# A change to a kernel

A Trainium2 kernel in raw Bass. Each change is traced through the code before it is run; then its result is given, and at the end why.

## The inputs

From the reference program:

~~~python
D_MODEL = 1024
BATCH = 1
SEQ = 256
DEPTH = 1
N_META = 16
EPS = 1e-6
MLA_HEADS = 8
Q_LORA = 384
KV_LORA = 256
QK_NOPE = 64
QK_ROPE = 32
V_DIM = 64
ROPE_BASE = 10000.0
Q_BLOCK = 128
LRU_WIDTH = D_MODEL
LRU_BLOCKS = 8
LRU_BW = LRU_WIDTH // LRU_BLOCKS
CONV_WIDTH = 4
LRU_C = 8.0
N_EXPERTS = 32
TOP_K = 4
D_FF = D_MODEL
SWIGLU_ALPHA = 1.702
SWIGLU_LIMIT = 7.0
EXPERT_BLOCK = 128
OFF_CQ = 0
OFF_CKV = OFF_CQ + Q_LORA
OFF_KR = OFF_CKV + KV_LORA
OFF_RX = OFF_KR + QK_ROPE
OFF_RG = OFF_RX + LRU_WIDTH
OFF_GATE = OFF_RG + LRU_WIDTH
D_IN = OFF_GATE + 2 * D_MODEL
kernel_name = 'hybrid_mla_rglru_moe_meta'
_drawn_inputs = setup_inputs
def setup_inputs(seed: int = 0) -> dict:
    key = jax.random.key(seed)
    ks = jax.random.split(key, 32)
    f32 = jnp.float32
    def nrm(k, shape, scale):
        return jax.random.normal(k, shape, f32) * scale
    def gain(k, shape):
        return 1.0 + 0.01 * jax.random.normal(k, shape, f32)
    L = DEPTH
    a0 = jax.random.uniform(ks[13], (L, LRU_WIDTH), f32, 0.9, 0.999)
    return {
        'x': nrm(ks[0], (BATCH, SEQ, D_MODEL), 1.0),
        'meta_tokens': nrm(ks[1], (N_META, D_MODEL), 1.0),
        'norm_mix_g': gain(ks[2], (L, D_MODEL)),
        'w_in': nrm(ks[3], (L, D_MODEL, D_IN), D_MODEL ** -0.5),
        'b_gate': nrm(ks[4], (L, 2 * D_MODEL), 0.02),
        'q_norm_g': gain(ks[5], (L, Q_LORA)),
        'w_uq': nrm(ks[6], (L, Q_LORA, MLA_HEADS * (QK_NOPE + QK_ROPE)), Q_LORA ** -0.5),
        'kv_norm_g': gain(ks[7], (L, KV_LORA)),
        'w_ukv': nrm(ks[8], (L, KV_LORA, MLA_HEADS * (QK_NOPE + V_DIM)), KV_LORA ** -0.5),
        'w_ao': nrm(ks[9], (L, MLA_HEADS * V_DIM, D_MODEL), (MLA_HEADS * V_DIM) ** -0.5),
        'conv_w': nrm(ks[10], (L, CONV_WIDTH, LRU_WIDTH), CONV_WIDTH ** -0.5),
        'conv_b': nrm(ks[11], (L, LRU_WIDTH), 0.02),
        'w_rg_a': nrm(ks[12], (L, LRU_BLOCKS, LRU_BW, LRU_BW), LRU_BW ** -0.5),
        'b_rg_a': nrm(ks[14], (L, LRU_WIDTH), 0.02),
        'w_rg_x': nrm(ks[15], (L, LRU_BLOCKS, LRU_BW, LRU_BW), LRU_BW ** -0.5),
        'b_rg_x': nrm(ks[16], (L, LRU_WIDTH), 0.02),
        'rg_lambda': jnp.log(a0) - jnp.log1p(-a0),
        'w_ro': nrm(ks[17], (L, LRU_WIDTH, D_MODEL), LRU_WIDTH ** -0.5),
        'w_out': nrm(ks[18], (L, D_MODEL, D_MODEL), D_MODEL ** -0.5),
        'norm_ffn_g': gain(ks[19], (L, D_MODEL)),
        'w_router': nrm(ks[20], (L, D_MODEL, N_EXPERTS), D_MODEL ** -0.5),
        'b_router': nrm(ks[21], (L, N_EXPERTS), 0.01),
        'w_up': nrm(ks[22], (L, N_EXPERTS, D_MODEL, 2 * D_FF), D_MODEL ** -0.5),
        'b_up': nrm(ks[23], (L, N_EXPERTS, 2 * D_FF), 0.02),
        'w_down': nrm(ks[24], (L, N_EXPERTS, D_FF, D_MODEL), D_FF ** -0.5),
        'b_down': nrm(ks[25], (L, N_EXPERTS, D_MODEL), 0.02),
        'norm_final_g': gain(ks[26], (D_MODEL,)),
    }
def setup_inputs(seed=0):
    import zlib
    import numpy as np
    out = dict(_drawn_inputs(seed))
    spreads = {}
    factors = {'b_gate': 3.245,
     'q_norm_g': 4.503,
     'kv_norm_g': 3.686,
     'b_rg_a': 33.802,
     'b_rg_x': 13.977,
     'b_up': 5.218,
     'b_down': 20.99,
     'norm_final_g': 176.431,
     'conv_b': 3.084,
     'norm_ffn_g': 3.097,
     'b_router': 4.33}
    for name, (base, spread) in spreads.items():
        noise = np.random.default_rng([zlib.crc32(name.encode()), seed]).standard_normal(out[name].shape)
        drawn = base * np.exp(spread * noise) if base else spread * noise
        out[name] = __import__('jax').numpy.asarray(drawn.astype(out[name].dtype))
    for name, factor in factors.items():
        out[name] = (out[name] * factor).astype(out[name].dtype)
    return out
~~~

## The kernel

This version passes the check below. Parts that the changes do not touch are left out, as marked.

~~~python
import math
from contextlib import ExitStack
import numpy as np
import concourse.bass as bass
from concourse import mybir
F32 = mybir.dt.float32
I32 = mybir.dt.int32
ALU = mybir.AluOpType
ACT = mybir.ActivationFunctionType
AX_X = mybir.AxisListType.X
P = 128
D = 1024
# ... lines 13 to 23 left out
E = 32
TOP_K = 4
# ... lines 26 to 33 left out
KT = D // P
QT = Q_LORA // P
KVT = KV_LORA // P
TT = SEQ // P
# ... lines 38 to 40 left out
KEYS_AT = (slice(0, KEYS0), slice(KEYS0, KEYS))
# ... lines 42 to 44 left out
SLOT = 2048
CAP = 64
BLOCKS = SEQ // CAP
UNROLL = 4
# ... lines 49 to 56 stand in the diff
            ("conv_b", 8), ("b_rg_a", 8), ("b_rg_x", 8), ("rg_lambda", 8), ("norm_ffn_g", 8)]
VEC_AT = {}
_n = 0
for _name, _rows in VEC_ROWS:
    VEC_AT[_name] = _n
    _n += _rows
NVEC = _n
CA = {}
_n = 0
for _name, _w in (("ones", 128), ("ident", 128), ("mask", 272), ("rot", 32), ("cos", T), ("sin", T), ("head", 2), ("fold", 32)):
# ... lines 67 to 72 stand in the diff
    CB[_name] = (_n, _n + _w)
    _n += _w
# ... lines 75 to 88 left out
    a[:, slice(*CA["fold"])] = np.tile(np.eye(ROPE, dtype=np.float32), (P // ROPE, 1))
# ... lines 90 to 121 left out
def pack_mixer(g):
    packed = np.zeros((M0, P, SLOT), np.float32)
    for n, (kind, a, w) in enumerate(LOADS):
# ... lines 125 to 141 left out
            else:
                flat = m[:, :, a:a + w]
# ... lines 144 to 157 stand in the diff
        SPARE = 32
        work = sb("work", [P, WORK])
        ps = ctx.enter_context(nc.psum_tensor("ps", [P, 8, 512], F32))
        at = [0]
        def view(n, start=None):
            a = at[0] if start is None else start
            if start is None:
                at[0] += n
            assert a + n <= WORK, (a, n)
            return work[:, a:a + n]
# ... lines 168 to 191 left out
        S = view(2 * 2 * KEYS, gel_at + KT * SEQ + 128).rearrange("p (k c t) -> p k c t", k=2, c=2)
# ... lines 193 to 206 left out
        spread = view(P, rg_at + KT * T + T)
# ... lines 208 to 222 stand in the diff
        xeT = view(KT * P, LATE + 4736).rearrange("p (k t) -> p k t", k=KT)
        bias = view(D, LATE + 4736)
        hT = view(KT * P, LATE + 4736).rearrange("p (k t) -> p k t", k=KT)
        actT2 = view(512, LATE + 4736).rearrange("p (j t) -> p j t", j=4)
# ... lines 227 to 233 stand in the diff
        lgs = view(TT * (TOP_K + E), LATE + 6272).rearrange("p (i e) -> p i e", i=TT)
        lg = lgs[:, :, TOP_K:]
# ... lines 236 to 242 stand in the diff
        w12_22 = view(SLOT, SPARE + UNIT + SLOT).rearrange("p (k n) -> p k n", k=4)
        w21_11 = view(SLOT, SPARE + 2 * UNIT).rearrange("p (k n) -> p k n", k=4)
# ... lines 245 to 262 left out
        def quad(j):
# ... lines 264 to 273 stand in the diff
        pick_e = ca[:, late_ca + 656:late_ca + 656 + NCOL]
        flag_i = sb("flag_i", [1, 1], I32)
# ... lines 276 to 280 left out
        RING = [ring_unit(j) for j in range(6)] + [spare_unit(0), spare_unit(1), ring_unit(6), ring_unit(7),
# ... lines 282 to 289 left out
        ident = ca[:, slice(*CA["ident"])]
        ones = ca[:, slice(*CA["ones"])]
# ... lines 292 to 297 left out
        def v(name, i):
            c = VEC_AT[name] + i
            return vec[:, c:c + 1]
# ... lines 301 to 322 left out
        rs2 = col(2)
# ... lines 324 to 326 left out
        cmax = col(2)
# ... lines 328 to 333 left out
        weights_used = sem("weights_used")
        const_in, vec_in_s, x_in_s = (
            sem(n) for n in ("const_in", "vec_in_s", "x_in_s"))
        xT_in_s = [sem(f"xT_in{c}") for c in range(4)]
        head_in = [sem(f"head_in{c}") for c in range(4)]
        moe_in, bdn_in, gfin_in = (
            sem(n) for n in ("moe_in", "bdn_in", "gfin_in"))
        dve_chain = sem("dve_chain")
        softplus_in, sp_exp, hc_ready, consts_set = (
# ... lines 343 to 350 stand in the diff
        lora_std, lora_ready, krot_done, qrot_done, rope_ready = (
            sem(n) for n in ("lora_std", "lora_ready", "krot_done", "qrot_done", "rope_ready"))
# ... lines 353 to 360 left out
        branch_done, branch_read, h_half, h_sumsq = (
            sem(n) for n in ("branch_done", "branch_read", "h_half", "h_sumsq"))
        wsum_ready, msum_ready, product_done = (
# ... lines 364 to 382 stand in the diff
            sem(n) for n in ("lin_ready", "act_ready", "actT_done", "actT_ready", "y_ready"))
        turn2_done, turn2_ready, y2_ready, last_scat = (
            sem(n) for n in ("turn2_done", "turn2_ready", "y2_ready", "last_scat"))
# ... lines 386 to 405 left out
        def _(spe):
# ... lines 407 to 410 left out
            for n, (kind, a, w) in enumerate(LOADS):
# ... lines 412 to 419 left out
                used = load_width(kind, w)
# ... lines 421 to 424 left out
            def fetch(n, c):
                r = UNITS_E * (n % 2) + c
                spe.dma_start(RING[r], w_exp[n, c // 2, :, UNIT * (c % 2):UNIT * (c % 2) + UNIT]).then_inc(unit_loaded[r], 16)
            def fetch_half(n, c, h):
                r = UNITS_E * (n % 2) + c
                a = UNIT * (c % 2) + SLOT * h
# ... lines 431 to 456 stand in the diff
                    else:
                        spe.wait_ge(weights_used, used + SPAN)
# ... lines 459 to 502 left out
        def _(pe):
# ... lines 504 to 795 left out
            def turn_h(i, c):
                pe.wait_ge(h_half, ((2, 1), (3, 4))[i][c])
                for k in range(4 * c, 4 * c + 4):
# ... lines 799 to 815 stand in the diff
            product(4, m11, w12_22).then_inc(product_done, 1)
            pe.wait_ge(recT_read, 2)
            product(5, m22, w21_11).then_inc(product_done, 1)
# ... lines 819 to 832 left out
            product(2, m21_22, w11, 2, 4).then_inc(weights_used, 1)
            pe.wait_ge(msum_ready, 5)
# ... lines 835 to 872 stand in the diff
                    ins = nc.tensor.transpose(ps[:, bank, P * i:P * i + P], gpick[:, i, :], ident)
                return ins
            def scatter(i, rows, turned):
                for c in range(2):
                    ins = nc.tensor.matmul(ps[:, 4 + 2 * i + c, :], turned[CAP * c:CAP * c + CAP, i, :],
# ... lines 878 to 892 stand in the diff
            def turn_act():
# ... lines 894 to 914 left out
            def alone(n):
                landings = 1 if n < 2 else 1 + min(n, 8) // 2 + (n >= E - 2)
                def unit_of(c):
# ... lines 918 to 923 stand in the diff
                def unit_of(c):
# ... lines 925 to 927 left out
            def even(n, unit_of):
                def at_start(k):
# ... lines 930 to 944 left out
            def odd(n, unit_of):
                def between(k):
# ... lines 947 to 962 left out
                pe.wait_ge(xeT_ready, n + 3)
# ... lines 964 to 993 stand in the diff
            up_bias(1)
# ... lines 995 to 1114 left out
        def _(act):
# ... lines 1116 to 1119 left out
            act.wait_ge(softplus_in, 1)
            nc.scalar.activation(sp[:, 0:8], sp[:, 0:8], ACT.Exp, scale=-1.0).then_inc(sp_exp, 1)
# ... lines 1122 to 1128 stand in the diff
            def read(job):
                n = JOB[job]
# ... lines 1131 to 1190 left out
            def attention_exp(s):
# ... lines 1192 to 1194 left out
                for b in range(TT):
                    for c in range(2):
                        j = 4 * (s % 2) + 2 * b + c
                        rows = S[:, s % 2, c, KEYS_AT[b]]
                        ins = nc.scalar.activation(rows, rows, ACT.Exp, bias=nmx[:, j:j + 1], accum_out=sm[:, j:j + 1])
                ins.then_inc(exp_done, 1)
            def moe_loads(job):
                kind, i = job
                if kind == "ga" and i < 4:
# ... lines 1204 to 1210 stand in the diff
                    act.dma_start(brt, b_router[0:1, :].broadcast_to([P, E])).then_inc(moe_in, 16)
                if job == ("ga", 6):
                    act.dma_start(upper, cb_in[:, slice(*CB["upper"])]).then_inc(moe_in, 16)
# ... lines 1214 to 1221 left out
            def decay(p):
# ... lines 1223 to 1225 left out
                for k in range(2):
                    i = 2 * p + k
                    nc.scalar.activation(av[:, k, :], tr[:, k, :], ACT.Exp, bias=hc[:, i:i + 1], scale=hc[:, i:i + 1])
                    nc.scalar.activation(th[:, k, :], tr[:, k, :], ACT.Tanh, bias=nhc[:, i:i + 1],
                                         scale=nhc[:, i:i + 1])
# ... lines 1231 to 1254 left out
            for j in range(4):
# ... lines 1256 to 1290 stand in the diff
                for h in range(2):
# ... lines 1292 to 1308 stand in the diff
                act.wait_ge(glu_ready, n + 1)
                nc.scalar.activation(sg, hg, ACT.Sigmoid, scale=ALPHA).then_inc(sig_done, 1)
# ... lines 1311 to 1315 left out
            def odd(n):
                act.wait_ge(gpickT_done, n + 1)
                read_route(gpickT, 2).then_inc(gpickT_ready, 1)
                act.wait_ge(glu_ready, n + 1)
# ... lines 1320 to 1326 stand in the diff
            even(0)
            act.wait_ge(glu_ready, 2)
            nc.scalar.activation(sg, hg, ACT.Sigmoid, scale=ALPHA).then_inc(sig_done, 1)
            act.wait_ge(gpickT_done, 2)
            read_route(gpickT, 2).then_inc(gpickT_ready, 1)
# ... lines 1332 to 1338 stand in the diff
                for u in range(0, UNROLL, 2):
# ... lines 1340 to 1356 left out
            with act.If(over > 0):
                with act.Fori(0, BLOCKS - 1) as j:
                    with act.Fori(0, E) as e:
# ... lines 1360 to 1367 stand in the diff
                        act.wait_ge(glu_ready, n + 1)
                        nc.scalar.activation(sg, hg, ACT.Sigmoid, scale=ALPHA).then_inc(sig_done, 1)
# ... lines 1370 to 1390 left out
        def _(dve):
            chain = [0]
            def link(ins):
                chain[0] += 1
                ins.then_inc(dve_chain, 1)
                dve.wait_ge(dve_chain, chain[0])
# ... lines 1397 to 1413 left out
            V.tensor_scalar(hbg, vec[:, VEC_AT["b_gate"]:VEC_AT["b_gate"] + 16], 0.5, None, ALU.mult)
# ... lines 1415 to 1679 left out
            for i in range(KT):
# ... lines 1681 to 1687 stand in the diff
            rec_sums()
            dve.wait_ge(recT_read, 2)
# ... lines 1690 to 1694 left out
            dve.wait_ge(recT_read, 4)
# ... lines 1696 to 1704 stand in the diff
                                          ALU.is_equal, ALU.mult)
# ... lines 1706 to 1709 left out
            def logits(i):
# ... lines 1711 to 1737 stand in the diff
            add_half(0, 1, 4, 0.5)
            link(add_half(1, 1, 4, 0.5))
            dve.wait_ge(product_done, 2)
            add_half(0, 0, 5, 0.5)
            link(add_half(1, 0, 5, 0.5))
            dve.wait_ge(product_done, 3)
            add_half(0, 0, 6, 0.5)
            link(add_half(1, 1, 6, 0.5))
# ... lines 1746 to 1752 stand in the diff
            V.tensor_scalar(ss2[:, 0:1], ss2[:, 0:1], 1.0 / D, EPS, ALU.mult, ALU.add).then_inc(h_var, 1)
            dve.wait_ge(h_std, 1)
            link(V.reciprocal(rs2[:, 0:1], rs2[:, 0:1]))
# ... lines 1756 to 1784 stand in the diff
                ins = V.scalar_tensor_tensor(out=posm[:, :, E * j:E * j + w], in0=rank[:, :, 0:w], scalar=1.0,
# ... lines 1786 to 1794 left out
                    ins = V.tensor_scalar(gate[:, i, E * j:E * j + w], lg[:, i, 0:w], esum[:, i:i + 1], None, ALU.mult)
# ... lines 1796 to 1805 stand in the diff
                dve.wait_ge(weights_used, used)
                V.tensor_scalar(hg, ps[:, 0, :], LIMIT, None, ALU.min).then_inc(glu_ready, 1)
                V.tensor_scalar(hl, ps[:, 1, :], LIMIT, -LIMIT, ALU.min, ALU.max).then_inc(hidden_read, 1)
                dve.wait_ge(hidden_read, n + 1)
                V.scalar_tensor_tensor(out=hl, in0=hl, scalar=1.0, in1=hg, op0=ALU.add, op1=ALU.mult)\
                 .then_inc(lin_ready, 1)
                dve.wait_ge(lin_ready, n + 1)
                dve.wait_ge(sig_done, n + 1)
                V.tensor_tensor(hl, hl, sg, ALU.mult).then_inc(act_ready, 1)
# ... lines 1815 to 1869 left out
            V.reciprocal(rsf[:, 1:2], rsf[:, 1:2]).then_inc(f_rs, 1)
            dve.wait_ge(f_rs, 2)
# ... lines 1872 to 1878 stand in the diff
    arrays = {k: np.ascontiguousarray(np.asarray(a)) for k, a in inputs.items()}
    arrays["vec"] = np.ascontiguousarray(np.concatenate([arrays[name].reshape(rows, P) for name, rows in VEC_ROWS], axis=0).T)
# ... lines 1881 to 1886 stand in the diff
    units = np.concatenate([up.reshape(E, KT // SPAN, P, SPAN * SLOT), down.reshape(E, 4 // SPAN, P, SPAN * SLOT)],
# ... lines 1888 to 1900 left out
~~~

## The check

Each version is built for the chip and then run in the instruction-level simulator with its race detector on. The run must end, and the outputs must be finite and agree with the reference within bounds. A version can fail by a data race, a semaphore race, a deadlock, NaN or inf, wrong values, a read of memory that it has not written, or a refusal by the build. The simulator fills memory that was never written with NaN and refuses most reads of bytes that still belong to an earlier tile.

## Change 1, to the kernel above

~~~diff
--- before.py
+++ after.py
@@ -49,8 +49,8 @@
 PAIRED = (E - 12) // UNROLL
 PER_EXPERT = 12
 SPAN = 2
-HALVED = (0, 1, 2, 3, 4, 5, 10, 11)
-SECOND_HALVED = (7, 8, 9, 10, 11)
+HALVED = (0, 1, 2, 4, 5, 10, 11)
+SECOND_HALVED = (6, 7, 8, 9, 10, 11)
 UNITS_E = PER_EXPERT // SPAN
 NCOL = E * BLOCKS + UNROLL
 VEC_ROWS = [("norm_mix_g", 8), ("q_norm_g", 3), ("kv_norm_g", 2), ("b_gate", 16), ("conv_w", 32),
@@ -67,6 +67,7 @@
     CA[_name] = (_n, _n + _w)
     _n += _w
 NCA = _n
+LATE_CA = CA["mask"][0] + 656 + NCOL
 CB = {}
 _n = 0
 for _name, _w in (("upper", 128), ("slot_id", 128), ("pick", NCOL), ("block_base", NCOL)):
@@ -144,14 +145,14 @@
         packed[n, :, :load_width(kind, w)] = flat.reshape(P, -1)
     return packed
 def layer(nc, x_in, xT_in, vec_in, ca_in, cb_in, w_mix, b_gate,
-          norm_ffn_g, w_router, b_router, w_exp, b_up, b_down, norm_final_g, out):
+          w_router, b_router, w_exp, b_up, b_down, norm_final_g, out):
     with ExitStack() as ctx:
         def sb(name, shape, dt=F32):
             return ctx.enter_context(nc.sbuf_tensor(name, shape, dt))
         def sem(name):
             return ctx.enter_context(nc.semaphore(name))
         ring = sb("ring", [P, SLOTS, SLOT])
-        ca = sb("ca", [P, NCA])
+        ca = sb("ca", [P, LATE_CA + 128])
         vec = sb("vec", [P, NVEC])
         small = sb("small", [P, 160])
         WORK = 22944
@@ -208,15 +209,15 @@
         mT = view(KT * SEQ, rg_at).rearrange("p (k t) -> p k t", k=KT)
         UNIT = SPAN * SLOT
         LATE = SPARE + 4 * UNIT
-        xn2 = view(TT * D, LATE).rearrange("p (i d) -> p i d", i=TT)
-        sqx = xn2
-        gfin = xn2[:, 0, :]
+        sqx = view(TT * D, LATE).rearrange("p (i d) -> p i d", i=TT)
         X = view(TT * D, LATE + 2048).rearrange("p (i d) -> p i d", i=TT)
-        hg = view(512, LATE + 2048)
-        hl = view(512, LATE + 2560)
-        sg = view(512, LATE + 3072)
-        actT = view(512, LATE + 3584).rearrange("p (j t) -> p j t", j=4)
-        y = view(512, LATE + 3584)
+        gfin = X[:, 0, :]
+        seventh = view(SLOT, LATE)
+        hg = view(512, LATE)
+        hl = view(512, LATE + 512)
+        sg = view(512, LATE + 1024)
+        actT = view(512, LATE + 1536).rearrange("p (j t) -> p j t", j=4)
+        y = view(512, LATE + 1536)
         bup = view(512, LATE + 4096)
         sel = view(2 * CAP, LATE + 4608).rearrange("p (b t) -> p b t", b=2)
         selm = view(TT * E, LATE + 4608 + CAP).rearrange("p (i e) -> p i e", i=TT)
@@ -227,7 +228,7 @@
         gpickT = view(TT * P, LATE + 5760).rearrange("p (i t) -> p i t", i=TT)
         wr = view(KT * E, LATE + 5760).rearrange("p (k e) -> p k e", k=KT)
         rank = view(TT * E, LATE + 5760).rearrange("p (i e) -> p i e", i=TT)
-        pick = view(TT * P, LATE + 6016).rearrange("p (i u t) -> p i u t", i=TT, u=2)
+        pick = [view(P, LATE + 6016 + P * (1 - i)).rearrange("p (u t) -> p u t", u=2) for i in range(TT)]
         upper = view(P, LATE + 6016)
         logT = view(P, LATE + 6144)
         gpick = view(TT * P, LATE + 6272).rearrange("p (i t) -> p i t", i=TT)
@@ -236,7 +237,6 @@
         brt = view(E, LATE + 6344)
         block_base = view(NCOL, LATE + 6376)
         assert LATE + 6528 <= WORK
-        counts = view(E, 0)
         def weight_block(kind, a):
             return ring[:, LOAD_AT[(kind, a)] % SLOTS, :].rearrange("p (k n) -> p k n", k=4)
         w22, w21, w11, w12 = (weight_block("out", n) for n in range(4))
@@ -264,10 +264,12 @@
             i, c = QUADS[j]
             return gtok[:, i, 512 * c:512 * c + 512]
         y2 = hg
-        gpickT2 = view(TT * P, LATE + 3072).rearrange("p (i t) -> p i t", i=TT)
-        gffn = view(D, SPARE + 2 * UNIT)
-        topless = view(TT * (TOP_K + E), SPARE + 2 * UNIT + D).rearrange("p (i e) -> p i e", i=TT)
+        gpickT2 = view(TT * P, LATE + 1024).rearrange("p (i t) -> p i t", i=TT)
+        hT2 = view(KT * P, LATE).rearrange("p (k t) -> p k t", k=KT)
+        BDN = ((0, ca[:, LATE_CA:LATE_CA + 128]), (128, vec[:, 0:96]), (224, view(32, 0)))
+        g8 = vec[:, VEC_AT["norm_ffn_g"]:VEC_AT["norm_ffn_g"] + KT].rearrange("p (k a) -> p k a", a=1)
         late_ca = CA["mask"][0]
+        topless = ca[:, late_ca:late_ca + TT * (TOP_K + E)].rearrange("p (i e) -> p i e", i=TT)
         posm = ca[:, late_ca:late_ca + TT * NCOL].rearrange("p (i n) -> p i n", i=TT)
         gate = ca[:, late_ca + 264:late_ca + 264 + TT * NCOL].rearrange("p (i n) -> p i n", i=TT)
         slot_id = ca[:, late_ca + 528:late_ca + 656]
@@ -343,8 +345,8 @@
             sem(n) for n in ("softplus_in", "sp_exp", "hc_ready", "consts_set"))
         xsq_act, xsum_done, xstd_done, xn_ready = (
             sem(n) for n in ("xsq_act", "xsum_done", "xstd_done", "xn_ready"))
-        rstd_ready, rstd_done, sel0_ready, logits_read, xw_ready = (
-            sem(n) for n in ("rstd_ready", "rstd_done", "sel0_ready", "logits_read", "xw_ready"))
+        rstd_ready, rstd_done, logits_read, xw_ready = (
+            sem(n) for n in ("rstd_ready", "rstd_done", "logits_read", "xw_ready"))
         xs_read = sem("xs_read")
         proj_done, proj_read, lora_sq, lora_sum, lora_var = (
             sem(n) for n in ("proj_done", "proj_read", "lora_sq", "lora_sum", "lora_var"))
@@ -364,19 +366,21 @@
             sem(n) for n in ("wsum_ready", "msum_ready", "product_done"))
         asum_ready, token_done, token_read, gate_summed, gate_tanh = (
             sem(n) for n in ("asum_ready", "token_done", "token_read", "gate_summed", "gate_tanh"))
-        rec_ready, recT_done, recT_read, bias_in, gffn_in = (
-            sem(n) for n in ("rec_ready", "recT_done", "recT_read", "bias_in", "gffn_in"))
+        rec_ready, recT_done, recT_read = (
+            sem(n) for n in ("rec_ready", "recT_done", "recT_read"))
+        seventh_in, ahead_in = (sem(n) for n in ("seventh_in", "ahead_in"))
         wsum4_ready, osum_ready = (sem(n) for n in ("wsum4_ready", "osum_ready"))
-        h_var, h_std, xn2_ready = (
-            sem(n) for n in ("h_var", "h_std", "xn2_ready"))
+        gather_head, xeT_head = (sem(n) for n in ("gather_head", "xeT_head"))
+        h_var, h_std = (
+            sem(n) for n in ("h_var", "h_std"))
         wr_ready, hT_done, hT_ready, hT_ready2, logits_done = (
             sem(n) for n in ("wr_ready", "hT_done", "hT_ready", "hT_ready2", "logits_done"))
         mask_ready, gexp_done, pos_done, logT_done, logT_ready, gate_ready = (
             sem(n) for n in ("mask_ready", "gexp_done", "pos_done", "logT_done", "logT_ready", "gate_ready"))
         gateT_done, flag_ready, pick_ready, route_ready = (
             sem(n) for n in ("gateT_done", "flag_ready", "pick_ready", "route_ready"))
-        gather_done, xeT_ready, seeded, counts_read = (
-            sem(n) for n in ("gather_done", "xeT_ready", "seeded", "counts_read"))
+        gather_done, xeT_ready, counts_read = (
+            sem(n) for n in ("gather_done", "xeT_ready", "counts_read"))
         gpickT_done, gpickT_ready, hidden_read, glu_ready, sig_done = (
             sem(n) for n in ("gpickT_done", "gpickT_ready", "hidden_read", "glu_ready", "sig_done"))
         lin_ready, act_ready, actT_done, actT_ready, y_ready = (
@@ -431,26 +435,38 @@
                 spe.dma_start(RING[r][:, SLOT * h:SLOT * h + SLOT], w_exp[n, c // 2, :, a:a + SLOT]).then_inc(unit_loaded[r], 16)
             for c in range(6):
                 spe.wait_ge(weights_used, M0 - SLOTS + SPAN * (c + 1))
-                fetch(0, c)
+                if c == 3:
+                    fetch_half(0, 3, 0)
+                    spe.dma_start(RING[3][:, SLOT:2 * SLOT], w_exp[2, 1, :, UNIT + SLOT:UNIT + 2 * SLOT]).then_inc(ahead_in, 16)
+                else:
+                    fetch(0, c)
+                if c == 2:
+                    fetch_half(1, 0, 0)
             fetch_half(1, 5, 1)
             spe.wait_ge(recT_done, 4)
-            fetch(1, 0)
+            fetch_half(1, 0, 1)
             fetch_half(1, 1, 0)
             spe.wait_ge(product_done, 1)
             fetch_half(1, 1, 1)
+            spe.wait_ge(product_done, 2)
+            fetch_half(1, 4, 0)
             spe.wait_ge(product_done, 3)
             fetch_half(1, 5, 0)
             for h in range(4):
                 spe.wait_ge(weights_used, M0 - 4 + h + 1)
                 fetch_half(1, 2 + h // SPAN, h % SPAN)
             fetch_half(1, 4, 1)
-            spe.wait_ge(xn2_ready, TT + 1)
-            fetch_half(1, 4, 0)
+            spe.wait_ge(h_sumsq, TT + 1)
+            spe.wait_ge(logT_done, TT)
+            spe.dma_start(seventh, w_exp[0, 1, :, UNIT + SLOT:UNIT + 2 * SLOT]).then_inc(seventh_in, 16)
             for n in range(2, 8):
                 for c in range(UNITS_E):
                     r = UNITS_E * (n % 2) + c
                     used = M0 + PER_EXPERT * (n - 2) + SPAN * c
-                    if n < 4 and r in HALVED:
+                    if n == 2 and c == 3:
+                        spe.wait_ge(weights_used, used + 1)
+                        fetch_half(n, c, 0)
+                    elif n < 4 and r in HALVED:
                         for h in range(SPAN):
                             spe.wait_ge(weights_used, used + h + 1)
                             fetch_half(n, c, h)
@@ -799,17 +815,25 @@
                     ins = nc.tensor.transpose(ps[:, 4 + 2 * i + c, P * (k % 4):P * (k % 4) + P],
                                               X[:, i, P * k:P * k + P], ident)
                 ins.then_inc(hT_done, 1)
-            def router(i):
+            def router(i, turned):
                 pe.wait_ge(hT_ready, i + 1)
                 for k in range(KT):
                     if k == 4:
                         pe.wait_ge(hT_ready2, i + 1)
+                    if i == 1 and k == 6:
+                        pe.wait_ge(hT_ready, 3)
                     q = E * (k % 4)
-                    ins = nc.tensor.matmul(ps[q:q + E, 0, 0:P], wr[:, k, :], hT[:, k, :], start=(k < 4), stop=(k >= 4))
+                    ins = nc.tensor.matmul(ps[q:q + E, 0, 0:P], wr[:, k, :], turned[:, k, :], start=(k < 4), stop=(k >= 4))
                 ins.then_inc(logT_done, 1)
             def fold(i):
                 pe.wait_ge(logT_ready, i + 1)
                 nc.tensor.matmul(ps[:, (1, 3)[i], 0:E], logT, pick_e[:, 0:E], start=True, stop=True).then_inc(logits_done, 1)
+            def turn_last():
+                pe.wait_ge(hT_ready, 2)
+                pe.wait_ge(h_half, 4)
+                for k in range(4, KT):
+                    ins = nc.tensor.transpose(ps[:, (7, 6)[k // 6], P * (k % 2):P * (k % 2) + P], X[:, 1, P * k:P * k + P], ident)
+                ins.then_inc(hT_done, 1)
             pe.wait_ge(token_read, 12)
             pe.wait_ge(osum_ready, 5)
             pe.wait_ge(recT_read, 1)
@@ -835,38 +859,37 @@
             product(3, m21, w12, 0, 2)
             turn_h(1, 0)
             product(3, m21, w12, 2, 4).then_inc(weights_used, 1)
-            pe.wait_ge(wr_ready, 1)
-            router(0)
-            turn_h(1, 1)
+            pe.wait_ge(wr_ready, 2)
+            router(0, hT)
+            turn_last()
             fold(0)
-            def up_bias(par):
-                for q in range(4):
+            router(1, hT2)
+            nc.tensor.matmul(ps[:, 5, 0:192], ident, X[:, 0, 0:192], start=True, stop=True)
+            fold(1)
+            def up_bias(par, lo=0, hi=4):
+                for q in range(lo, hi):
                     c, b = q % 2, q // 2
                     nc.tensor.matmul(ps[CAP * c:CAP * c + CAP, b, :], sel[E * q:E * q + E, par, :],
                                      bup[E * q:E * q + E, :], start=True, stop=False)
             def seed(i, c):
                 return nc.tensor.matmul(ps[:, 4 + 2 * i + c, :], ident, X[:, i, 512 * c:512 * c + 512], start=True, stop=True)
             seed(0, 0)
-            router(1)
+            pe.wait_ge(mask_ready, 1)
+            nc.tensor.matmul(ps[:, 7, 0:E], upper, selm[:, 0, :], start=True, stop=True).then_inc(pos_done, 1)
+            nc.tensor.matmul(ps[:, 2, 0:E], ones, selm[:, 0, :], start=True, stop=False)
+            pe.wait_ge(mask_ready, 2)
+            nc.tensor.matmul(ps[:, 2, 0:E], upper, selm[:, 1, :], start=False, stop=True).then_inc(pos_done, 1)
             seed(0, 1)
-            fold(1)
-            seed(1, 0)
-            pe.wait_ge(mask_ready, 1)
-            nc.tensor.matmul(ps[:, 2, 0:E], upper, selm[:, 0, :], start=True, stop=True)
-            nc.tensor.matmul(ps[:, 2, E:2 * E], ones, selm[:, 0, :], start=True, stop=False, skip_group_check=True)
-            pe.wait_ge(mask_ready, 2)
-            nc.tensor.matmul(ps[:, 2, E:2 * E], upper, selm[:, 1, :], start=False, stop=True, skip_group_check=True)\
-              .then_inc(pos_done, 1)
-            nc.tensor.matmul(ps[:, 3, 0:E], ones, selm[:, 0, :], start=True, stop=False)
-            nc.tensor.matmul(ps[:, 3, 0:E], ones, selm[:, 1, :], start=False, stop=True).then_inc(pos_done, 1)
-            pe.wait_ge(sel0_ready, 1)
-            pe.wait_ge(logits_read, 1)
-            up_bias(0)
-            def gather(h, bank):
-                for j in range(4):
+            def gather(h, bank, lo=0):
+                for j in range(lo, 4):
                     for i in range(TT):
-                        ins = nc.tensor.matmul(ps[:, bank, P * j:P * j + P], xn2[:, i, P * (4 * h + j):P * (4 * h + j) + P],
-                                               pick[:, i, :, :], start=(i == 0), stop=(i == TT - 1))
+                        ins = nc.tensor.matmul(ps[:, bank, P * j:P * j + P], X[:, i, P * (4 * h + j):P * (4 * h + j) + P],
+                                               pick[i], start=(i == 0), stop=(i == TT - 1))
+                return ins
+            def gather_first(i):
+                for j in range(2):
+                    ins = nc.tensor.matmul(ps[:, 6 + j, 0:P], X[:, i, P * j:P * j + P], pick[i],
+                                           start=(i == 0), stop=(i == TT - 1))
                 return ins
             def turn_route(bank):
                 for i in range(TT):
@@ -878,15 +901,19 @@
                                            rows[CAP * c:CAP * c + CAP, :], start=False, stop=True,
                                            skip_group_check=True)
                 return ins
-            def up(u, unit_of, at_start, between):
+            def up(u, unit_of, at_start, between, own_last=False):
                 for k in range(KT):
                     at_start(k)
                     if k % SPAN == 0:
                         wu = unit_of(k // SPAN).rearrange("p (s n) -> p s n", s=SPAN)
+                    wk = wu[:, k % SPAN, :]
+                    if own_last and k == KT - 1:
+                        pe.wait_ge(seventh_in, 16)
+                        wk = seventh
                     for q in range(4):
                         c, b = q % 2, q // 2
                         ins = nc.tensor.matmul(ps[CAP * c:CAP * c + CAP, b, :], xeT[:, k, CAP * (u % 2):CAP * (u % 2) + CAP],
-                                               wu[:, k % SPAN, 512 * q:512 * q + 512], start=False, stop=(k == KT - 1))
+                                               wk[:, 512 * q:512 * q + 512], start=False, stop=(k == KT - 1))
                     ins.then_inc(weights_used, 1)
                     between(k)
                 return ins
@@ -918,6 +945,8 @@
                     r = UNITS_E * (n % 2) + c
                     halves = (n >= 1 and r in SECOND_HALVED) + (n >= 2 and r in HALVED)
                     pe.wait_ge(unit_loaded[r], 16 * (landings + halves))
+                    if n == 2 and c == 3:
+                        pe.wait_ge(ahead_in, 16)
                     return RING[r]
                 return unit_of
             def paired(it, u):
@@ -964,30 +993,46 @@
                 pe.wait_ge(act_ready, n + 1)
                 turn_act()
                 down(n, unit_of)
-            pe.wait_ge(xn2_ready, TT)
+            pe.wait_ge(pick_ready, 1)
+            gather_first(0)
             pe.wait_ge(pick_ready, 2)
-            pe.wait_ge(counts_read, 1)
-            gather(0, 3).then_inc(gather_done, 1)
-            seed(1, 1).then_inc(seeded, 1)
+            gather_first(1).then_inc(gather_head, 1)
+            pe.wait_ge(logits_read, 1)
+            up_bias(0)
             def first_start(k):
-                if k % 4 == 0:
-                    pe.wait_ge(xeT_ready, k // 4 + 1)
+                if k == 0:
+                    pe.wait_ge(xeT_head, 1)
+                if k == 2:
+                    pe.wait_ge(xeT_ready, 1)
+                if k == 4:
+                    pe.wait_ge(xeT_ready, 2)
             def first_between(k):
+                if k == 0:
+                    gather(0, 3, 2).then_inc(gather_done, 1)
+                    nc.tensor.matmul(ps[:, 7, 0:E], ones, selm[:, 0, :], start=True, stop=False)
+                    nc.tensor.matmul(ps[:, 7, 0:E], ones, selm[:, 1, :], start=False, stop=True).then_inc(pos_done, 1)
                 if k == 1:
-                    pe.wait_ge(xn2_ready, TT + 1)
                     gather(1, 2).then_inc(gather_done, 1)
+                if k == 2:
+                    seed(1, 0)
+                if k == 6:
+                    pe.wait_ge(counts_read, 1)
+                    seed(1, 1)
                 if k == 4:
                     pe.wait_ge(gate_ready, 1)
                     for i in range(TT):
                         ins = nc.tensor.transpose(ps[:, 2, P * i:P * i + P], gate[:, i, 0:P], ident)
                     ins.then_inc(gateT_done, 1)
-            up(0, alone(0), first_start, first_between)
+            up(0, alone(0), first_start, first_between, own_last=True)
             pe.wait_ge(y_ready, 1)
-            pe.wait_ge(bdn_in, 32)
+            pe.wait_ge(bdn_in, 16 * len(BDN))
             for i in range(TT):
-                for c in range(2):
-                    nc.tensor.matmul(ps[:, 4 + 2 * i + c, :], gpickT[CAP * c:CAP * c + E, i, :], y[CAP * c:CAP * c + E, :],
-                                     start=False, stop=True, skip_group_check=True)
+                for q in range(4):
+                    for o, rows in BDN:
+                        a = 256 * (q % 2) + o
+                        w = rows.shape[1]
+                        nc.tensor.matmul(ps[:, 4 + 2 * i + q // 2, a:a + w], gpickT[E * q:E * q + E, i, :],
+                                         rows[E * q:E * q + E, :], start=False, stop=True, skip_group_check=True)
             pe.wait_ge(route_ready, 1)
             turn_route(2).then_inc(gpickT_done, 1)
             pe.wait_ge(hidden_read, 1)
@@ -1122,7 +1167,7 @@
             for c in range(4):
                 act.wait_ge(xT_in_s[c], 16)
                 nc.scalar.activation(xsq[:, 2 * c:2 * c + 2, :], xT[:, 2 * c:2 * c + 2, :], ACT.Square).then_inc(xsq_act, 1)
-            act.dma_start(ca[:, P:], ca_in[:, P:]).then_inc(const_in, 16)
+            act.dma_start(ca[:, P:NCA], ca_in[:, P:]).then_inc(const_in, 16)
             nc.scalar.activation(dummy[:, 1:2], dummy[:, 1:2], ACT.Sqrt)
             act.wait_ge(xsum_done, 1)
             nc.scalar.activation(rx_std, ps[:, 7, 0:T // 4], ACT.Sqrt, bias=epsc, scale=1.0 / D).then_inc(xstd_done, 1)
@@ -1204,7 +1249,7 @@
                     c, b = i % 2, i // 2
                     act.dma_start(bup[E * i:E * i + E, :], b_up[0, :, F * b + 512 * c:F * b + 512 * c + 512]).then_inc(moe_in, 16)
                 if job == ("ga", 3):
-                    act.dma_start(bias, b_gate[0:1, D:2 * D].broadcast_to([P, D])).then_inc(bias_in, 16)
+                    act.dma_start(bias, b_gate[0:1, D:2 * D].broadcast_to([P, D])).then_inc(moe_in, 16)
                 if job == ("ga", 4):
                     act.dma_start(wr, w_router[0].rearrange("(k p) e -> p k e", p=P)).then_inc(moe_in, 16)
                 if job == ("ga", 5):
@@ -1256,35 +1301,41 @@
                 act.wait_ge(gate_summed, j + 1)
                 nc.scalar.activation(quad(j), quad(j), ACT.Tanh, scale=0.5).then_inc(gate_tanh, 1)
             act.wait_ge(product_done, 2)
-            act.dma_start(gffn, norm_ffn_g[0:1, :].broadcast_to([P, D])).then_inc(gffn_in, 16)
-            def read_hT(i):
+            for o, rows in BDN:
+                act.dma_start(rows, b_down[:, o:o + rows.shape[1]]).then_inc(bdn_in, 16)
+            def read_hT(i, turned):
                 act.wait_ge(hT_done, 2 + i)
-                nc.scalar.activation(hT[:, 0:4, :], ps[:, 4 + 2 * i, :].rearrange("p (k t) -> p k t", k=4),
+                nc.scalar.activation(turned[:, 0:4, :], ps[:, 4 + 2 * i, :].rearrange("p (k t) -> p k t", k=4),
                                      ACT.Copy).then_inc(hT_ready, 1)
-            def read_logT(i):
-                act.wait_ge(logT_done, i + 1)
-                nc.scalar.activation(logT, ps[:, 0, 0:P], ACT.Copy).then_inc(logT_ready, 1)
             act.wait_ge(h_half, 2)
             nc.scalar.activation(sqx[:, 0, :], X[:, 0, :], ACT.Square, accum_out=ss2[:, 0:1]).then_inc(h_sumsq, 1)
-            read_hT(0)
+            read_hT(0, hT)
             act.wait_ge(h_var, 1)
             nc.scalar.activation(rs2[:, 0:1], ss2[:, 0:1], ACT.Sqrt).then_inc(h_std, 1)
             act.wait_ge(h_half, 3)
             nc.scalar.activation(sqx[:, 1, 0:512], X[:, 1, 0:512], ACT.Square, accum_out=ss2[:, 1:2]).then_inc(h_sumsq, 1)
-            read_logT(0)
-            read_hT(1)
+            read_hT(1, hT2)
+            act.wait_ge(logT_done, 1)
+            nc.scalar.activation(logT, ps[:, 0, 0:P], ACT.Copy).then_inc(logT_ready, 1)
             act.wait_ge(h_half, 4)
             nc.scalar.activation(sqx[:, 1, 512:1024], X[:, 1, 512:1024], ACT.Square, accum_out=ss2h).then_inc(h_sumsq, 1)
+            act.wait_ge(hT_done, 4)
+            nc.scalar.activation(hT2[:, 6:8, :], ps[:, 6, 0:2 * P].rearrange("p (k t) -> p k t", k=2), ACT.Copy)\
+              .then_inc(hT_ready, 1)
             act.wait_ge(h_sumsq, 3)
             act.wait_ge(h_var, 2)
             nc.scalar.activation(rs2[:, 1:2], ss2h, ACT.Sqrt, bias=ssb, scale=1.0 / D).then_inc(h_std, 1)
-            read_logT(1)
+            act.wait_ge(logT_done, 2)
+            nc.scalar.activation(logT, ps[:, 0, 0:P], ACT.Copy).then_inc(logT_ready, 1)
             act.wait_ge(mask_ready, TT)
+            act.wait_ge(xeT_head, 1)
             for i in range(TT):
                 nc.scalar.activation(lg[:, i, :], lg[:, i, :], ACT.Exp, bias=nm1[:, i:i + 1]).then_inc(gexp_done, 1)
-            def read_gather(h, bank):
-                nc.scalar.activation(xeT[:, 4 * h:4 * h + 4, :], ps[:, bank, :].rearrange("p (j t) -> p j t", j=4),
-                                     ACT.Copy).then_inc(xeT_ready, 1)
+            def read_gather(h, bank, lo=0):
+                for j in range(lo, 4):
+                    ins = nc.scalar.activation(xeT[:, 4 * h + j, :], ps[:, bank, P * j:P * j + P], ACT.Copy,
+                                               scale=v("norm_ffn_g", 4 * h + j))
+                return ins
             def read_route(turned, bank):
                 return nc.scalar.activation(turned, ps[:, bank, 0:SEQ].rearrange("p (i t) -> p i t", i=TT), ACT.Copy)
             def read_act(n, turned, banks, o):
@@ -1292,17 +1343,10 @@
                     act.wait_ge(actT_done, n * 2 + (h + 1))
                     nc.scalar.activation(turned[:, 2 * h:2 * h + 2, :],
                                          ps[:, banks[h], o[h]:o[h] + 256].rearrange("p (j t) -> p j t", j=2), ACT.Copy)                      .then_inc(actT_ready, 1)
-            act.wait_ge(pos_done, 2)
-            nc.scalar.activation(counts, ps[:, 3, 0:E], ACT.Copy).then_inc(counts_read, 1)
             act.wait_ge(gather_done, 1)
-            read_gather(0, 3)
-            act.wait_ge(seeded, 1)
-            act.wait_ge(xn2_ready, TT + 1)
-            act.wait_ge(hT_done, 2 * TT)
-            for c in range(2):
-                act.dma_start(y[CAP * c:CAP * c + E, :], b_down[0, :, 512 * c:512 * c + 512]).then_inc(bdn_in, 16)
+            read_gather(0, 3, 2).then_inc(xeT_ready, 1)
             act.wait_ge(gather_done, 2)
-            read_gather(1, 2)
+            read_gather(1, 2).then_inc(xeT_ready, 1)
             act.wait_ge(gateT_done, 1)
             read_route(gpickT, 2).then_inc(y_ready, 1)
             def even(n):
@@ -1320,7 +1364,7 @@
                 nc.scalar.activation(sg, hg, ACT.Sigmoid, scale=ALPHA).then_inc(sig_done, 1)
                 for h in range(2):
                     act.wait_ge(gather_done, n + (h + 2))
-                    read_gather(h, 3 - h)
+                    read_gather(h, 3 - h).then_inc(xeT_ready, 1)
                 read_act(n, actT, (3, 2), (0, 0))
                 act.wait_ge(weights_used, n * PER_EXPERT + (M0 + PER_EXPERT))
                 nc.scalar.activation(y, ps[:, 3, :], ACT.Copy).then_inc(y_ready, 1)
@@ -1332,7 +1376,7 @@
             read_act(1, actT, (3, 2), (0, 0))
             for h in range(2):
                 act.wait_ge(gather_done, 3 + h)
-                read_gather(h, 2)
+                read_gather(h, 2).then_inc(xeT_ready, 1)
             act.wait_ge(weights_used, M0 + 2 * PER_EXPERT)
             nc.scalar.activation(y, ps[:, 3, :], ACT.Copy).then_inc(y_ready, 1)
             with act.Fori(0, (E - 4) // UNROLL) as it:
@@ -1360,8 +1404,7 @@
                         n = j * E + e + E
                         act.wait_ge(gather_done, n + 1)
                         for h in range(2):
-                            ins = nc.scalar.activation(xeT[:, 4 * h:4 * h + 4, :],
-                                                       ps[:, 3 - h, :].rearrange("p (j t) -> p j t", j=4), ACT.Copy)
+                            ins = read_gather(h, 3 - h)
                         ins.then_inc(xeT_ready, 1)
                         act.wait_ge(gpickT_done, n)
                         read_route(gpickT, 2).then_inc(gpickT_ready, 1)
@@ -1681,7 +1724,7 @@
                 merge_attn(i)
             dve.wait_ge(attn_ready, NU)
             row_sums(x11, x12, x21, x22)
-            dve.wait_ge(bias_in, 16)
+            dve.wait_ge(moe_in, 16 * 11)
             link(V.tensor_tensor(b_step, b_step, b_lo, ALU.subtract))
             gate_sums()
             row_sums(g11, g12, g21, g22)
@@ -1696,9 +1739,11 @@
             V.tensor_tensor(m21_22, m21, m22, ALU.add).then_inc(msum_ready, 1)
             V.tensor_tensor(m21, m21, m11, ALU.subtract).then_inc(msum_ready, 1)
             def pick_tokens(n):
-                at_slot = slot_id.rearrange("p (i u t) -> p i u t", i=1, u=2).broadcast_to([P, TT, 2, CAP])
-                wanted = posm[:, :, bass.ds(n, 2)].rearrange("p i (u t) -> p i u t", t=1).broadcast_to([P, TT, 2, CAP])
-                return V.tensor_tensor(pick, at_slot, wanted, ALU.is_equal)
+                for i in range(TT):
+                    for u in range(2):
+                        ins = V.tensor_scalar(pick[i][:, u, :], slot_id[:, 0:CAP], posm[:, i, bass.ds(n + u, 1)], rs2[:, i:i + 1],
+                                              ALU.is_equal, ALU.mult)
+                return ins
             def route(n):
                 for i in range(TT):
                     ins = V.tensor_scalar(gpick[:, i, :], slot_id, posm[:, i, bass.ds(n, 1)], gate[:, i, bass.ds(n, 1)],
@@ -1711,27 +1756,26 @@
                 dve.wait_ge(logits_done, i + 1)
                 link(V.scalar_tensor_tensor(out=lg[:, i, :], in0=ps[:, (1, 3)[i], 0:E], scalar=rs2[:, i:i + 1], in1=brt,
                                             op0=ALU.mult, op1=ALU.add))
-                if i == 1:
+                if i == 0:
                     dve.sem_inc(logits_read, 1)
                 link(V.max(t8[:, i, :], lgs[:, i, :]))
             def choose(i):
                 link(V.match_replace(topless[:, i, :], t8[:, i, :], lgs[:, i, :], MASKED))
                 V.tensor_tensor(selm[:, i, :], topless[:, i, TOP_K:], lg[:, i, :], ALU.not_equal).then_inc(mask_ready, 1)
-            def normed(i, lo, hi):
-                V.scalar_tensor_tensor(out=xn2[:, i, lo:hi], in0=X[:, i, lo:hi], scalar=rs2[:, i:i + 1], in1=gffn[:, lo:hi],
-                                       op0=ALU.mult, op1=ALU.mult).then_inc(xn2_ready, 1)
+            def rank_pick(i, bank):
+                dve.wait_ge(pos_done, i + 1)
+                link(V.scalar_tensor_tensor(out=rank[:, i, :], in0=ps[:, bank, 0:E], scalar=1.0, in1=selm[:, i, :],
+                                            op0=ALU.add, op1=ALU.mult))
+                for u in range(2):
+                    ins = V.tensor_scalar(pick[i][:, u, :], slot_id[:, 0:CAP], rank[:, i, u:u + 1], rs2[:, i:i + 1],
+                                          ALU.is_equal, ALU.mult)
+                ins.then_inc(pick_ready, 1)
             def add_half(i, c, bank, scale):
                 xi = X[:, i, 512 * c:512 * c + 512]
                 return V.scalar_tensor_tensor(out=xi, in0=ps[:, bank, :], scalar=scale, in1=xi, op0=ALU.mult, op1=ALU.add)
-            def copy_hT(i, done):
-                dve.wait_ge(hT_done, done)
-                V.tensor_copy(hT[:, 4:8, :], ps[:, 5 + 2 * i, :].rearrange("p (k t) -> p k t", k=4))\
-                 .then_inc(hT_ready2, 1)
-            dve.wait_ge(moe_in, 16 * 10)
-            g8 = vec[:, VEC_AT["norm_ffn_g"]:VEC_AT["norm_ffn_g"] + KT].rearrange("p (k a) -> p k a", a=1)
             V.tensor_tensor(wr, wr, g8.broadcast_to([P, KT, E]), ALU.mult).then_inc(wr_ready, 1)
             V.tensor_scalar(sel[:, 0, :], ones[:, 0:CAP], pick_e[:, 0:1], None, ALU.mult)\
-             .then_inc(sel0_ready, 1)
+             .then_inc(wr_ready, 1)
             V.memset(lgs[:, :, 0:TOP_K], -MASKED)
             dve.wait_ge(x_in_s, 16 * TT)
             dve.wait_ge(product_done, 1)
@@ -1746,7 +1790,8 @@
             dve.wait_ge(weights_used, M0 - 3)
             add_half(0, 1, 0, 0.5).then_inc(h_half, 1)
             link(add_half(0, 0, 0, -0.5))
-            copy_hT(0, 1)
+            dve.wait_ge(hT_done, 1)
+            V.tensor_copy(hT[:, 4:8, :], ps[:, 5, :].rearrange("p (k t) -> p k t", k=4)).then_inc(hT_ready2, 1)
             dve.wait_ge(weights_used, M0 - 2)
             add_half(0, 0, 1, 0.5).then_inc(h_half, 1)
             dve.wait_ge(h_sumsq, 1)
@@ -1756,29 +1801,25 @@
             dve.wait_ge(weights_used, M0 - 1)
             add_half(1, 0, 2, 0.5).then_inc(h_half, 1)
             link(add_half(1, 1, 2, -0.5))
-            dve.wait_ge(gffn_in, 16)
-            normed(0, 0, D)
             dve.wait_ge(h_sumsq, 2)
             V.tensor_scalar(ssb, ss2[:, 1:2], 1.0 / D, EPS, ALU.mult, ALU.add).then_inc(h_var, 1)
             dve.wait_ge(weights_used, M0)
             add_half(1, 1, 3, 0.5).then_inc(h_half, 1)
-            copy_hT(1, 4)
+            dve.wait_ge(hT_done, 4)
+            V.tensor_copy(hT2[:, 4:6, :], ps[:, 7, 0:2 * P].rearrange("p (k t) -> p k t", k=2)).then_inc(hT_ready2, 1)
             logits(0)
             choose(0)
             dve.wait_ge(h_std, 2)
             link(V.reciprocal(rs2[:, 1:2], rs2[:, 1:2]))
-            normed(1, 0, 512)
             logits(1)
+            choose(1)
+            rank_pick(0, 7)
+            dve.wait_ge(mask_ready, TT)
+            rank_pick(1, 2)
             V.tensor_scalar(nm1.rearrange("p (i k) -> p i k", k=1), t8[:, :, TOP_K:TOP_K + 1], -1.0, None, ALU.mult)
-            choose(1)
-            normed(1, 512, D)
-            dve.wait_ge(mask_ready, TT)
-            dve.wait_ge(pos_done, 1)
-            link(V.scalar_tensor_tensor(out=rank, in0=ps[:, 2, 0:TT * E].rearrange("p (i e) -> p i e", i=TT), scalar=1.0,
-                                        in1=selm, op0=ALU.add, op1=ALU.mult))
-            V.tensor_tensor(pick, slot_id.rearrange("p (i u t) -> p i u t", i=1, u=2).broadcast_to([P, TT, 2, CAP]),
-                            rank[:, :, 0:2].rearrange("p i (u t) -> p i u t", t=1).broadcast_to([P, TT, 2, CAP]),
-                            ALU.is_equal).then_inc(pick_ready, 2)
+            dve.wait_ge(gather_head, 1)
+            V.tensor_tensor(xeT[:, 0:2, :], ps[:, 6:8, 0:P], g8[:, 0:2, :].broadcast_to([P, 2, P]), ALU.mult)\
+             .then_inc(xeT_head, 1)
             for j in range(BLOCKS + 1):
                 w = min(E, NCOL - E * j)
                 bb = block_base[:, E * j:E * j + w].rearrange("p (a n) -> p a n", a=1).broadcast_to([P, TT, w])
@@ -1796,10 +1837,11 @@
             ins.then_inc(gate_ready, 1)
             dve.wait_ge(gate_ready, 1)
             route(0)
-            dve.wait_ge(pos_done, 2)
+            dve.wait_ge(pos_done, 3)
             select(1, 1).then_inc(route_ready, 1)
+            dve.wait_ge(pos_done, 3)
+            V.tensor_reduce(cmax[:, 0:1], ps[:, 7, 0:E], AX_X, ALU.max).then_inc(counts_read, 1)
             dve.wait_ge(counts_read, 1)
-            link(V.tensor_reduce(cmax[:, 0:1], counts, AX_X, ALU.max))
             link(V.tensor_scalar(cmax[:, 1:2], cmax[:, 0:1], CAP + 0.5, None, ALU.is_gt))
             V.tensor_copy(flag_i[0:1, 0:1], cmax[0:1, 1:2]).then_inc(flag_ready, 1)
             def activation(n, used):
@@ -1872,7 +1914,7 @@
             V.scalar_tensor_tensor(out=fin[:, 1, 0:512], in0=ps[:, 6, :], scalar=rsf[:, 1:2],
                                    in1=gfin[:, 0:512], op0=ALU.mult, op1=ALU.mult).then_inc(fin_dve, 1)
 _INS = ["x", "xT", "vec", "ca", "cb", "w_mix", "b_gate",
-        "norm_ffn_g", "w_router", "b_router", "w_exp", "b_up", "b_down", "norm_final_g"]
+        "w_router", "b_router", "w_exp", "b_up", "b_down", "norm_final_g"]
 def kernel(**inputs):
     import concourse.bacc as _bacc
     from concourse.bass_utils import run_bass_kernel_spmd as _run
@@ -1881,6 +1923,7 @@
     h0 = np.concatenate([arrays["meta_tokens"], arrays["x"][0]], axis=0)
     arrays["xT"] = np.ascontiguousarray(h0.T.reshape(KT, P, T).transpose(1, 0, 2))
     arrays["w_mix"] = pack_mixer(arrays)
+    arrays["b_down"] = np.ascontiguousarray(arrays["b_down"][0].reshape(E, 4, D // 4).transpose(1, 0, 2).reshape(4 * E, D // 4))
     arrays["ca"], arrays["cb"] = constants()
     up = arrays.pop("w_up")[0].reshape(E, KT // SPAN, SPAN, P, 2 * F).transpose(0, 1, 3, 2, 4)
     down = arrays.pop("w_down")[0].reshape(E, 4 // SPAN, 2 * SPAN, P, D).transpose(0, 1, 3, 2, 4)
~~~

### Trace

1. The diff in order:
- HALVED loses 3 and SECOND_HALVED gains 6.
- `LATE_CA` is added, and `ca` is sized `LATE_CA + 128`.
- The `norm_ffn_g` DRAM input goes away.
- xn2 is removed; `sqx`, `seventh`, `hg`, `hl`, `sg`, `actT`/`y` and `hT2` share LATE..LATE+2048; `gfin` moves onto X.
- `pick` becomes two tiles; `topless` moves to the mask columns of `ca`.
- `BDN` puts b_down in `ca`, `vec[:, 0:96]` and `view(32, 0)`.
- Semaphores: bias_in, gffn_in, sel0_ready, xn2_ready and seeded go; seventh_in, ahead_in, gather_head and xeT_head come.
- SP fetches: halves are reordered and two extra loads added.
- PE: router/fold/turn_last, ranks in banks 7 and 2, gather_first in banks 6 and 7, bias matmuls over BDN.
- ACT: BDN loads, hT2 reads, `read_gather` scaled by `v("norm_ffn_g", ...)`.
- DVE: `rank_pick`, xeT head product with `g8`, counts from bank 7.
- Host: b_down reshaped to [128, 256].

2. Late turns and banks. turn_h(0,1), turn_h(0,0), turn_h(1,0) and turn_last raise hT_done to 1, 2, 3, 4. turn_last writes k=4,5 to bank 7 and k=6,7 to bank 6. Does bank 6 still have a reader? `pe.wait_ge(hT_ready, 2)` covers ACT's read_hT(1). DVE's reads of banks 2 and 3 precede h_half 4, also awaited. Router(1) rewrites bank 0 only after fold(0) has waited logT_ready 1. These orders hold.

3. The LATE area. hT2 covers LATE..LATE+1024, which is where `sqx[:, 0, :]` was written. Before hT2's write ACT waits h_var 1, which DVE raises after h_sumsq 1. `seventh` covers LATE..LATE+2048; its DMA waits h_sumsq 3 (all squares done) and logT_done 2 (hT2 read). hg, the next writer, needs expert 0's up to finish, and that reads `seventh`. Closed.

4. Ranks and picks. selm0 goes to bank 7 (pos_done 1); ones·selm0 plus upper·selm1 go to bank 2 (pos_done 2). rank_pick(0, 7) reads bank 7 and raises pick_ready 1; gather_first(0) waits for that before writing banks 6 and 7. Bank 6's ACT read raised hT_ready 3, which router(1) awaited at k=6. DVE reads `ps[:, 6:8, 0:P]` after gather_head. Could the count matmuls overwrite bank 7 during that read? They sit in first_between(0), after first_start(0) waited xeT_head 1. No conflict.

5. topless and posm share mask columns of `ca`. topless's last read raises mask_ready; DVE waits mask_ready 2 before the posm loop. nm1 now precedes the xeT product on DVE, and ACT waits xeT_head before Exp. VectorE's queue is strict FIFO, and the increment hangs on the later instruction. Closed.

6. BDN spaces. CA widths give mask 256, rot 528, cos 560, sin 832, head 1104, fold 1106..1138. LATE_CA = 256 + 656 + 132 = 1044, so the first piece is ca 1044..1172, above pick_e (912..1044); the old constants there are mixer constants. Their readers are in lines left out. `view(32, 0)` is work 0..32, below SPARE = 32. Widths are 128 + 96 + 32 = 256 and the offsets agree with 1024/4.

7. The vec piece: which names lie in `vec[:, 0:96]`? From VEC_ROWS: norm_mix_g 0..8, q_norm_g 8..11, kv_norm_g 11..13, b_gate 13..29, conv_w 29..61, conv_b 61..69, b_rg_a 69..77, b_rg_x 77..85, rg_lambda 85..93, norm_ffn_g 93..101. The sum is 61 + 40 = 101. So the DMA `act.dma_start(rows, b_down[...])` with rows = `vec[:, 0:96]` writes columns 93, 94 and 95, which are norm_ffn_g tiles 0, 1 and 2. `BDN` spans all 128 partitions.

8. Are those columns still needed afterwards? Yes, in three places. `V.tensor_tensor(wr, wr, g8.broadcast_to(...))` reads 93..101. `V.tensor_tensor(xeT[:, 0:2, :], ps[:, 6:8, 0:P], g8[:, 0:2, :]...)` reads 93 and 94. `read_gather(0, 3, 2)` and every later `read_gather(0, ...)` take `scale=v("norm_ffn_g", 4 * h + j)`, which includes column 95 and, for later experts, 93 and 94.

9. Does a wait separate the DMA from those reads? The DMA is issued on ACT after product_done 2 and raises bdn_in. The only printed wait on bdn_in is PE's `pe.wait_ge(bdn_in, 16 * len(BDN))`, after `up(0, ...)`. DVE's xeT product raises xeT_head, which up(0) itself needs at k=0, so that read comes before PE's wait and after no bdn_in wait. ACT's read_gather(0, 3, 2) waits only gather_done 1. ACT issued the DMA, but issue is not completion: the Trainium skill's DMA page makes the full completion semaphore the ordering an author has. So the write to columns 93..95 and the reads on DVE and ACT are unordered. The wr product is not shown to be ordered before product_done 2 either, since wr_ready 2 is awaited only later, ahead of router(0).

10. Could the written value be harmless? The DMA puts b_down values (scaled by 20.99 × 0.02, about 0.4) over gains near 3.1. Later experts would scale three of the eight k-tiles by b_down entries. Even a lucky first read leaves wrong values in the rest, so both faults exist; the unordered accesses are met earlier.

11. The remaining fetches. For n=2, c=3 the second half comes early into RING[3] under ahead_in, and `unit_of` waits ahead_in 16 when n == 2 and c == 3. Expert 0's k=7 uses `seventh`, so RING[3]'s second half is not read for expert 0. HALVED without 3 leaves RING[3] one landing for expert 0 and one for expert 2, matching the counts. Nothing more is found there.

12. Forecast. The overlap of the BDN piece with norm_ffn_g is arithmetic on printed constants and does not depend on schedule. The race detector should meet the unordered DMA write and vector/scalar reads of vec columns 93..95 before any output comparison; wrong values rank second.

Verdict before the run: it fails with a data race (chance of passing: 4 in 100).

### Result

The version failed with a data race.

~~~text
RaceCondition: Single-core race (core 0)
READ(vec) without proper synchronization with prior op WRITE(vec) that updates bdn_in to 32, but this READ only waited on bdn_in >= 0. The prior op is SDMA packets on HWDGE queue of Activation (qActDynamicHW) engines 0,1,2,3,4,5,6,7,8,9,10,11,12,13,14,15 (#17 on engine 0).
Prior Instruction I-3217 : ACT DMACopy out=[dt.float32@vec_set:[[101, 128], [1, 96]]] in=[dt.float32@in_b_down_dram_set+128:[[256, 128], [1, 96]]] queue=qActDynamicHW mode=Copy oob_is_err=True cce_op=AluOpType.bypass single_packet=False ant_dge_precooked=True  update:S[bdn_in]+=16
Current Instruction I-4027 : DVE TensorTensor out=[dt.float32@work_set+22176:[[22944, 128], [1, 256]]] in=[dt.float32@work_set+22176:[[22944, 128], [1, 256]], dt.float32@vec_set+93:[[101, 128], [1, 8], [0, 32]]] op=AluOpType.mult  update:S[wr_ready]++1
~~~

## Trying a fix

Steps 7 to 9 found this fault. I-3217 is the ACT load of `vec[:, 0:96]`; I-4027 is the DVE `wr` product, reading from `vec_set+93` with no `bdn_in` wait. A repair must leave columns 93..100 alone; four added columns of `ca` replace the `vec` columns given up.

~~~diff
--- before.py
+++ after.py
@@ -153,5 +153,5 @@
             return ctx.enter_context(nc.semaphore(name))
         ring = sb("ring", [P, SLOTS, SLOT])
-        ca = sb("ca", [P, LATE_CA + 128])
+        ca = sb("ca", [P, LATE_CA + 132])
         vec = sb("vec", [P, NVEC])
         small = sb("small", [P, 160])
@@ -267,5 +267,5 @@
         gpickT2 = view(TT * P, LATE + 1024).rearrange("p (i t) -> p i t", i=TT)
         hT2 = view(KT * P, LATE).rearrange("p (k t) -> p k t", k=KT)
-        BDN = ((0, ca[:, LATE_CA:LATE_CA + 128]), (128, vec[:, 0:96]), (224, view(32, 0)))
+        BDN = ((0, ca[:, LATE_CA:LATE_CA + 132]), (132, vec[:, 0:92]), (224, view(32, 0)))
         g8 = vec[:, VEC_AT["norm_ffn_g"]:VEC_AT["norm_ffn_g"] + KT].rearrange("p (k a) -> p k a", a=1)
         late_ca = CA["mask"][0]
~~~

The widths 132, 92 and 32 still sum to 256, and loads and matmuls both take their offsets from `BDN`. The gains at `vec` 93..100 are no longer overwritten, so all three kinds of reader are safe. `ca` grows by 16 bytes per partition, from 1172 to 1176 columns, which likely fits. Left-out readers of old `ca`, `vec` or work columns 0..31, and faults the first race hid, remain the main risk. Chance of passing: 77 in 100.

The patched version failed with a data race.

~~~text
PsumBankConflict: PSUM bank conflict (core 0): PE WRITE(ps) and the earlier PE WRITE(ps) both use PSUM bank 4, partitions 0-31, and nothing orders them: the earlier instruction is PE instruction #665 and engine PE is only synchronized with PE instructions through #649. PSUM collision: two Tensor Engine matmuls from different row tiles (stationary operands at SBUF partitions 0 and 32, tiling mode 32x128) write the same PSUM bank quadrant (partitions 0-127 and 0-127) without ordering. The PE array runs different row tiles of one tiling mode concurrently; on trn2 this is NRT error 1004 (PSUM_COLLISION) at 4 or more fp32 columns per matmul and silently wrong sums at 1-2 columns. Order the two with a semaphore wait, or put them on different banks. (neuron-cc's scheduler fences such pairs, in a pass concourse does not run; Tile serializes the accesses to each PSUM bank.)
[cut]
~~~

### A second try, on top of the first

The run shows that the `vec` race is gone and that a second fault, which it hid, now appears; the message is cut at its end. It names two PE writes to bank 4 from stationary partitions 0 and 32, with the earlier one #665 and PE synchronized only through #649. In the new bias loop, q=0 takes `gpickT[0:32]` and q=1 takes `gpickT[32:64]`, and both write bank `4 + 2 * i + q // 2`, which is 4 for i=0. Disjoint columns do not help. The removed loop sent partitions 0 and 64 to different banks. The pairs 2/3 and i=1 slip alike. A repair must order them: even q uses banks 4 to 7 once, then a completion wait precedes odd q.

~~~diff
--- before.py
+++ after.py
@@ -369,5 +369,5 @@
         rec_ready, recT_done, recT_read = (
             sem(n) for n in ("rec_ready", "recT_done", "recT_read"))
-        seventh_in, ahead_in = (sem(n) for n in ("seventh_in", "ahead_in"))
+        seventh_in, ahead_in, bias_even = (sem(n) for n in ("seventh_in", "ahead_in", "bias_even"))
         wsum4_ready, osum_ready = (sem(n) for n in ("wsum4_ready", "osum_ready"))
         gather_head, xeT_head = (sem(n) for n in ("gather_head", "xeT_head"))
@@ -1027,11 +1027,15 @@
             pe.wait_ge(y_ready, 1)
             pe.wait_ge(bdn_in, 16 * len(BDN))
-            for i in range(TT):
-                for q in range(4):
-                    for o, rows in BDN:
-                        a = 256 * (q % 2) + o
-                        w = rows.shape[1]
-                        nc.tensor.matmul(ps[:, 4 + 2 * i + q // 2, a:a + w], gpickT[E * q:E * q + E, i, :],
-                                         rows[E * q:E * q + E, :], start=False, stop=True, skip_group_check=True)
+            for odd_q in range(2):
+                for i in range(TT):
+                    for q in range(odd_q, 4, 2):
+                        for o, rows in BDN:
+                            a = 256 * (q % 2) + o
+                            w = rows.shape[1]
+                            ins = nc.tensor.matmul(ps[:, 4 + 2 * i + q // 2, a:a + w], gpickT[E * q:E * q + E, i, :],
+                                                   rows[E * q:E * q + E, :], start=False, stop=True, skip_group_check=True)
+                if odd_q == 0:
+                    ins.then_inc(bias_even, 1)
+                    pe.wait_ge(bias_even, 1)
             pe.wait_ge(route_ready, 1)
             turn_route(2).then_inc(gpickT_done, 1)
~~~

Within each parity a bank receives only one row tile, and matmuls complete in order, so `bias_even` at 1 covers all twelve even matmuls before an odd one starts. The awaited increment precedes the wait in the same queue, so no deadlock arises. The change dropped five semaphores and added four, so `bias_even` restores the old count. A further fault in the rearranged expert pipeline, met only after this point, is the main risk. Chance of passing: 80 in 100.

The patched version passed the check.

The run confirms that the shortened `vec` piece and the single wait on `bias_even` together pass the check; nothing was run on a chip. The patch cures both faults and keeps `BDN`. It gives up the overlap of even with odd row tiles, and `ca` grows by four columns.

## Why change 1 failed

The deciding rule is the one in step 9: a DMA's data is known to have landed only from the full semaphore count, as the Trainium skill's DMA page has it. A wait on `bdn_in` before these reads would order them, but they would then read b_down values in place of the gains. The load has to come after the last read of the old values, or go elsewhere. In the earlier kernel the same `wr` product was safe as far as printed, because b_down went into `y` and no printed load wrote over the gains.

The second fault has its own rule, given by the second message and by the Trainium skill's PSUM page: matmuls from different row tiles of one tiling mode may run concurrently, so two of them may not write one bank quadrant unordered, even in disjoint columns. Queue order is not enough. Here every output covers all 128 partitions, so different banks, a semaphore wait or an explicit drain would serve. The removed loop had different banks, one for each `c`.

A chip would be harmed: after the load lands, `read_gather(0, ...)` scales later experts by b_down values in columns 93 to 95 (not run).

The trace in hindsight. The forecast was right, by the true cause. Step 7 decided it: 61 + 40 = 101 puts norm_ffn_g at 93..101 under `vec[:, 0:96]`; steps 8 and 9 found the readers and the missing wait. The result settles step 9's doubt about `wr`: it is unordered with the load. Step 10's wrong values were not seen in any run; the patched version lacks them, since its piece ends before column 92. The trace never examined the row tiles of the bias matmuls, and the first try's run showed a second fault there. Step 6 left the old constants' readers in `ca` to lines left out; the patched version, which loads four more columns there, raised no race over them. The same holds for the readers of `vec` columns 0..91 and of work columns 0..31: many of them stand in lines left out, so that the patch is safe for them rests on the passing run and not on printed code.

To carry over. When a change reuses part of a packed constant tensor as a DMA destination, sum the packing table to find which names the range covers, and check that the load is ordered after every read that still needs the old values, and that reads of the new values are ordered after the load's completion. When it splits a matmul over more row tiles, check also that no two of them in one tiling mode write one PSUM bank quadrant without a wait for the earlier one or an explicit drain between them.
